# A change to a kernel

A Trainium2 kernel in raw Bass. Each change is traced through the code before it is run; then its result is given, and at the end why.

## The inputs

From the reference program:

~~~python
D_MODEL = 1024
BATCH = 1
SEQ = 1024
DEPTH = 1
HEAD_DIM = 64
RET_HEADS = 8
NSA_Q_HEADS = 8
NSA_KV_HEADS = 2
NSA_GROUP = NSA_Q_HEADS // NSA_KV_HEADS
RET_WIDTH = RET_HEADS * HEAD_DIM
NSA_WIDTH = NSA_Q_HEADS * HEAD_DIM
MIX_WIDTH = RET_WIDTH + NSA_WIDTH
KV_WIDTH = NSA_KV_HEADS * HEAD_DIM
RET_CHUNK = 128
RET_THETA = 10000.0
ROPE_THETA = 500000.0
ROPE_DIM = HEAD_DIM // 4
CMP_BLOCK = 32
CMP_STRIDE = 16
CMP_HIDDEN = 256
SEL_BLOCK = 64
SEL_TOPK = 16
WINDOW = 512
NSA_QBLOCK = 64
N_BRANCH = 3
D_FF = 2816
CONV_WIDTH = 3
PLE_DIM = 256
EPS = 1e-6
IN_SIZES = [RET_WIDTH, RET_WIDTH, RET_WIDTH, RET_WIDTH,
            NSA_WIDTH,
            KV_WIDTH, KV_WIDTH, KV_WIDTH, KV_WIDTH, KV_WIDTH, KV_WIDTH,
            NSA_Q_HEADS * N_BRANCH]
IN_WIDTH = int(sum(IN_SIZES))
IN_SPLITS = [int(v) for v in np.cumsum(IN_SIZES)[:-1]]
kernel_name = 'hymba_retnet_nsa_convffn_ple'
_drawn_inputs = setup_inputs
def setup_inputs(seed: int = 0) -> dict:
    key = jax.random.key(seed)
    ks = jax.random.split(key, 24)
    nrm = lambda k, shape, s: jax.random.normal(k, shape, jnp.float32) * s
    L = DEPTH
    inp = {}
    inp['x'] = nrm(ks[0], (BATCH, SEQ, D_MODEL), 1.0)
    inp['p'] = nrm(ks[1], (DEPTH, BATCH, SEQ, PLE_DIM), 1.0)
    offset = jax.random.randint(ks[2], (BATCH, 1), 0, 4096, dtype=jnp.int32)
    inp['positions'] = offset + jnp.arange(SEQ, dtype=jnp.int32)[None, :]
    inp['norm_mix_w'] = 1.0 + nrm(ks[3], (L, D_MODEL), 0.02)
    inp['w_in'] = nrm(ks[4], (L, D_MODEL, IN_WIDTH), D_MODEL ** -0.5)
    inp['ret_gn_w'] = 1.0 + nrm(ks[5], (L, RET_WIDTH), 0.02)
    inp['cmp_pos'] = nrm(ks[6], (L, CMP_BLOCK, HEAD_DIM), 0.02)
    inp['cmp_k_w1'] = nrm(ks[7], (L, CMP_BLOCK * HEAD_DIM, CMP_HIDDEN), (CMP_BLOCK * HEAD_DIM) ** -0.5)
    inp['cmp_k_w2'] = nrm(ks[8], (L, CMP_HIDDEN, HEAD_DIM), CMP_HIDDEN ** -0.5)
    inp['cmp_v_w1'] = nrm(ks[9], (L, CMP_BLOCK * HEAD_DIM, CMP_HIDDEN), (CMP_BLOCK * HEAD_DIM) ** -0.5)
    inp['cmp_v_w2'] = nrm(ks[10], (L, CMP_HIDDEN, HEAD_DIM), CMP_HIDDEN ** -0.5)
    inp['w_out'] = nrm(ks[11], (L, MIX_WIDTH, D_MODEL), MIX_WIDTH ** -0.5)
    inp['norm_ffn_w'] = 1.0 + nrm(ks[12], (L, D_MODEL), 0.02)
    inp['ffn_w_up'] = nrm(ks[13], (L, D_MODEL, 2 * D_FF), D_MODEL ** -0.5)
    inp['ffn_conv_w'] = nrm(ks[14], (L, CONV_WIDTH, D_FF), CONV_WIDTH ** -0.5)
    inp['ffn_conv_b'] = nrm(ks[15], (L, D_FF), 0.01)
    inp['ffn_w_down'] = nrm(ks[16], (L, D_FF, D_MODEL), D_FF ** -0.5)
    inp['ple_w'] = nrm(ks[17], (L, PLE_DIM, D_MODEL), PLE_DIM ** -0.5)
    inp['ple_gate_w'] = nrm(ks[18], (L, D_MODEL, D_MODEL), D_MODEL ** -0.5)
    inp['final_norm_w'] = 1.0 + nrm(ks[19], (D_MODEL,), 0.02)
    return inp
def setup_inputs(seed=0):
    import zlib
    import numpy as np
    out = dict(_drawn_inputs(seed))
    spreads = {}
    factors = {'norm_mix_w': 3.512,
     'ret_gn_w': 6.956,
     'cmp_pos': 57.99,
     'norm_ffn_w': 11.945,
     'ffn_conv_b': 32.301,
     'final_norm_w': 22.845,
     'p': 8.0,
     'ple_w': 8.0,
     'ple_gate_w': 8.0}
    for name, (base, spread) in spreads.items():
        noise = np.random.default_rng([zlib.crc32(name.encode()), seed]).standard_normal(out[name].shape)
        drawn = base * np.exp(spread * noise) if base else spread * noise
        out[name] = __import__('jax').numpy.asarray(drawn.astype(out[name].dtype))
    for name, factor in factors.items():
        out[name] = (out[name] * factor).astype(out[name].dtype)
    return out
~~~

## The kernel

This version passes the check below. Parts that the changes do not touch are left out, as marked.

~~~python
from contextlib import ExitStack
import numpy as np
import concourse.bass as bass
from concourse import mybir
ALU = mybir.AluOpType
ACT = mybir.ActivationFunctionType
AX_X = mybir.AxisListType.X
F32 = mybir.dt.float32
F32R = mybir.dt.float32r
BF16 = mybir.dt.bfloat16
I32 = mybir.dt.int32
P = 128
S = 1024
D = 1024
NT = S // P
NK = D // P
HD = 64
RH = 8
QH = 8
G = 2
RG = QH // G
CMP_BLOCK, CMP_STRIDE, CMP_HID = 32, 16, 256
NCMP = (S - CMP_BLOCK) // CMP_STRIDE + 1
CJ = CMP_BLOCK // 2
# ... lines 25 to 33 left out
CH = 512
CW = [CH] * 6 + [2 * P + 3 * QH]
NCH = len(CW)
ROPE_R, ROPE_N = HD // 2, HD // 8
NA = ROPE_R + ROPE_N
PI_IN = 3.1415925
MAGIC = 1.5 * 2.0 ** 23
DBG = {}
C_ID = 0
# ... lines 43 to 49 left out
C_INV = C_CD + RH
C_HALF = C_INV + NA
C_N = C_HALF + NT
# ... lines 53 to 69 left out
    for at, half, theta in ((0, ROPE_R, 10000.0), (ROPE_R, ROPE_N, 500000.0)):
# ... lines 71 to 81 left out
class Region:
    def __init__(self, nc, at):
        self.nc, self.at = nc, at
    def put(self, name, shape, dt):
        size = {BF16: 2}.get(dt, 4) * int(np.prod(shape[1:]))
        t = self.nc.alloc_sbuf_tensor_at(name, shape, dt, offset=self.at)
        self.at += (size + 127) // 128 * 128
        return t
def build(nc, xt, x, pt, pos, cst_d, wmix_d, wffn_d, gnw, w_in, cpos, ck_w1, ck_w2, cv_w1, cv_w2,
          w_out, w_up, conv_d, w_down, ple_w, ple_gw, fnw, out):
    proj_d = nc.dram_tensor("proj_d", [S, 6 * CH + 2 * P], F32, **DBG).ap()
    reto_d = nc.dram_tensor("reto_d", [S, RH * HD], F32, **DBG).ap()
    ctx = ExitStack()
    with ctx:
        def sem(name):
            return ctx.enter_context(nc.semaphore(name))
        def sems(name, n):
            return [sem(f"{name}{i}") for i in range(n)]
        ps = ctx.enter_context(nc.psum_tensor("ps", [P, 8, 512], F32))
        base = Region(nc, 16512 + 64)
        cst = base.put("cst", [P, C_N], F32)
        ident_r = base.put("ident_r", [P, P], F32R)
# ... lines 104 to 107 left out
        ident_f = cst[:, C_ID:C_ID + P]
        diag_b, far_b = masks_b[:, 0:P], masks_b[:, P:2 * P]
        cmp_b = masks_b[:, 2 * P:].rearrange("p (t n) -> p t n", t=NT)
        START = base.at
        r1 = Region(nc, START)
        xth = r1.put("xth", [P, NK, S], F32R)
        xtl = r1.put("xtl", [P, NK, S], F32R)
# ... lines 115 to 126 stand in the diff
        ret_at = r1.at
        r = Region(nc, ret_at)
        rin = r.put("rin", [P, 4, CH], F32)
        q2_at = r.at
# ... lines 131 to 135 left out
        vh_at = r.at
# ... lines 137 to 143 left out
        stl = r.put("stl", [P, 4, P], F32R)
        stf = r.put("stf", [P, RH, HD], F32)
# ... lines 146 to 151 stand in the diff
        gst = r.put("gst", [P, 4, RH], F32)
        r = Region(nc, ret_at)
        xraw = r.put("xraw", [P, NK, S], F32)
        xsq = r.put("xsq", [P, 2, CH], F32)
        xacc = r.put("xacc", [P, S], F32)
        assert r.at <= r1.at + 44 * 1024
        r = Region(nc, ret_at)
# ... lines 159 to 166 left out
        a = Region(nc, START)
        nsah = a.put("nsah", [P, 4, S], F32R)
        nsal = a.put("nsal", [P, 4, S], F32R)
        reth = a.put("reth", [P, 4, S], F32R)
        retl = a.put("retl", [P, 4, S], F32R)
        OUT_AT = a.at
# ... lines 173 to 182 stand in the diff
        NPT = 2
        pth = a.put("pth", [P, NPT, 512], F32R)
# ... lines 185 to 211 stand in the diff
        NOW = NK
        OW_PLACE = (3, 4, 5, 0, 1, 2, 6, 7)
        owh, owl, owraw = [], [], []
        for i in range(NOW):
            o = Region(nc, LATE_AT + OW_PLACE[i] * 8 * CH * 2)
            owh.append(o.put(f"owh{i}", [P, 2, CH], F32R))
            owraw.append(nc.alloc_sbuf_tensor_at(f"owraw{i}", [P, 2, CH], F32, offset=o.at))
# ... lines 219 to 223 left out
        htl = f.put("htl", [P, NK, S], F32R)
        assert f.at == OUT_AT
        f = Region(nc, LATE_AT)
# ... lines 227 to 229 left out
        WD_AT = f.at
# ... lines 231 to 239 stand in the diff
        ffh = f.put("ffh", [P, 2, S], F32R)
        ffl = f.put("ffl", [P, 2, S], F32R)
        assert f.at >= OW_END
# ... lines 243 to 284 left out
        xt_in, w_in_s = sems("xt_in", NK), sems("w_in", RR)
        cst_r = sem("cst_r")
        xh_done, sq_done, xl_done = sem("xh_done"), sem("sq_done"), sem("xl_done")
        acc_done, ss_done, ms_done, rstd_done = sem("acc_done"), sem("ss_done"), sem("ms_done"), sem("rstd_done")
        red_done, sin_done = sem("red_done"), sem("sin_done")
        wh_done, wl_done, w_used = sem("wh_done"), sem("wl_done"), sem("w_used")
        pj_done, act_ev, dve_rd, dve_st = sem("pj_done"), sem("act_ev"), sem("dve_rd"), sem("dve_st")
# ... lines 292 to 298 left out
        tq_done, tk_done, qt_done, ks_done, kx_done = sem("tq_done"), sem("tk_done"), sem("qt_done"), sem("ks_done"), sem("kx_done")
        sc_done, sd_done, sth_done, stl_done = sem("sc_done"), sem("sd_done"), sem("sth_done"), sem("stl_done")
        cr_done, kv_done, in_done = sem("cr_done"), sem("kv_done"), sem("in_done")
        st_done, sh_done, sl_done = sem("st_done"), sem("sh_done"), sem("sl_done")
        oread, osub_done, osq_done, var_done, orstd_done, oout_done = (
            sem("oread"), sem("osub_done"), sem("osq_done"), sem("var_done"), sem("orstd_done"), sem("oout_done"))
        reto_s = sem("reto_s")
        NS = NCH * NT
# ... lines 307 to 309 left out
        def act_steps(s):
            return sum(u // NT in ACT_CH for u in range(s))
        def copy_steps(s):
            return sum(u // NT in (4, 5) for u in range(s))
        def stored(eng, s):
            eng.wait_ge(store_s[s % NST], 16 * (s // NST + 1))
# ... lines 316 to 331 left out
        def ret_slots(s, k, table):
            m = s * NK + k - RET0
            for r in (m // RSLOTS - 1, m // RSLOTS):
# ... lines 335 to 346 stand in the diff
        qk_done, nb_done, exp_done, norm_done, pv_done = (
            sem("qk_done"), sem("nb_done"), sem("exp_done"), sem("norm_done"), sem("pv_done"))
        swap_done, csum_done, nsah_done, nsal_done = sem("swap_done"), sem("csum_done"), sem("nsah_done"), sem("nsal_done")
# ... lines 350 to 353 left out
        wu_in, wd_in, taps_in = sems("wu_in", 2), sem("wd_in"), sems("taps_in", 2)
        wuh_done, wul_done, wdh_done, wdl_done = sem("wuh_done"), sem("wul_done"), sem("wdh_done"), sem("wdl_done")
        up_g, up_v, gate_ev, tap_done, conv_done, silu_done = (
            sem("up_g"), sem("up_v"), sem("gate_ev"), sem("tap_done"), sem("conv_done"), sem("silu_done"))
# ... lines 358 to 364 stand in the diff
        frs_done, fin_done = sem("frs_done"), sem("fin_done")
        out_s = sems("out_s", 2)
        NV = NT * G
# ... lines 368 to 440 left out
        def bc(ap, shape):
            return ap.to_broadcast(shape)
        block = ctx.enter_context(nc.Block())
        @block.sync
        def _(sp):
# ... lines 446 to 452 left out
            def load_x(half, k):
                if half:
                    sp.wait_ge(xt_in[k], 16)
                tok = slice(half * CH, (half + 1) * CH)
                sp.dma_start(xraw[:, k, tok], xt[k * P:(k + 1) * P, tok]).then_inc(xt_in[k], 16)
# ... lines 458 to 467 left out
            for k in range(3, NK):
# ... lines 469 to 471 left out
                if k == 4:
                    sp.dma_start(cst[:], cst_d).then_inc(cst_in, 16)
            for k in range(NK):
                load_x(1, k)
# ... lines 476 to 498 stand in the diff
                t, g_ = divmod(v, G)
                at = 4 * CH + g_ * RG * HD
                sp.dma_start(aqr[:, v % 2], proj_d[t * P:(t + 1) * P, at:at + RG * HD]).then_inc(aqr_in[v % 2], 16)
            def load_ret(t):
# ... lines 503 to 509 stand in the diff
            def load_ow(i):
                half, k = divmod(2 * i, NK)
                sp.dma_start(owraw[i][:], w_out[k * P:(k + 2) * P, half * CH:(half + 1) * CH].rearrange("(a p) n -> p a n", p=P)) \
                    .then_inc(xt_in[i], 16)
            sp.wait_ge(tr_full, turns_of["turn_p", NV - 2, len(key_tiles(NV - 2)) - 1] + 1)
            for i in range(3):
                load_ow(i)
            sp.wait_ge(qk_done, 2 * RG * NV)
            sp.dma_start(h[:], x.rearrange("(t p) d -> p t d", p=P)).then_inc(h_in, 16)
            sp.wait_ge(pv_done, len(outs_of))
            for i in range(3, NOW):
                load_ow(i)
            sp.dma_start(wfb[:], wffn_d.partition_broadcast(P)).then_inc(wfb_in, 16)
            def ffn_load(f, u, q, first):
                for i in range(2):
                    if first:
                        sp.wait_ge(exp_done, 2 * RG * NV)
# ... lines 527 to 537 left out
                sp.dma_start(taps[:, u], conv_d[bass.ds(f, 1)].rearrange("o p n -> p (o n)")).then_inc(taps_in[u], 16)
# ... lines 539 to 543 left out
            sp.dma_start(pwraw[:], ple_w.rearrange("(k p) n -> p k n", p=P)).then_inc(pw_in, 16)
# ... lines 545 to 617 left out
        def _(act):
# ... lines 619 to 644 left out
            def evac(s):
# ... lines 646 to 652 left out
                src, dst, by = ps[:, proj_bank(s), :], stage[:, s % NST, :], rstd[:, t:t + 1]
# ... lines 654 to 689 left out
            def qt_copy(r, f):
# ... lines 691 to 696 left out
                nc.scalar.activation(qt[:].rearrange("p a d -> p (a d)"), ps[:, 2, :], ACT.Copy).then_inc(qt_done, 1)
            def kx_copy(r, f):
                n = 2 * r + f
                act.wait_ge(ks_done, n + 1)
# ... lines 701 to 703 left out
                nc.scalar.activation(kx[0:HD], ks[HD:P].bitcast(F32), ACT.Copy).then_inc(kx_done, 1)
            def st_high(r, f):
                n = 2 * r + f
                act.wait_ge(sd_done, n + 1)
                if n:
                    act.wait_ge(in_done, n)
                nc.scalar.activation(sth[:], sd[:], ACT.Copy).then_inc(sth_done, 1)
            def state_high(r):
                if r == NT - 1:
                    return
                act.wait_ge(st_done, r + 1)
                if r:
                    act.wait_ge(cr_done, 2 * r)
                nc.scalar.activation(sh[:], stf[:], ACT.Copy).then_inc(sh_done, 1)
# ... lines 718 to 723 stand in the diff
                     41: [(o_square, ())]}
            for s in range(NS + 1):
                for k in range(NK):
                    if k == 0 and s >= 1:
                        evac(s - 1)
# ... lines 729 to 760 stand in the diff
                if v:
                    act.wait_ge(tr_full, turns_of["turn_q", v - 1] + 1)
                nc.scalar.activation(aq2[:, :, 0], aqr[:, v % 2].rearrange("p (r d) -> p r d", r=RG), ACT.Copy,
                                     scale=SCALE).then_inc(aqh_done, 1)
            def q_turned(st):
                v = st[1]
                act.wait_ge(tr_full, turns_of[st] + 1)
                if v >= 2:
                    act.wait_ge(qk_done, 2 * RG * (v - 1))
                nc.scalar.activation(aqt[:, v % 2], ps[:, turn_bank(st), :], ACT.Copy).then_inc(tr_h, 1)
            def exponentials(v, i):
                n, t = 2 * RG * v + i, v // G
                r_, br = divmod(i, 2)
# ... lines 774 to 788 left out
            def p_high(st):
# ... lines 790 to 795 left out
                nc.scalar.activation(to, ps[0:w, turn_bank(st), :], ACT.Copy).then_inc(tr_h, 1)
            def ret_high(st):
                t = st[1]
                act.wait_ge(tr_full, turns_of[st] + 1)
                nc.scalar.activation(reth[:, :, t * P:(t + 1) * P], ps[:, turn_bank(st), :].rearrange("p (k n) -> p k n", k=4),
                                     ACT.Copy).then_inc(tr_h, 1)
            def ow_high(i):
                ow_in(act, i)
                nc.scalar.activation(owh[i][:], owraw[i][:], ACT.Copy).then_inc(owh_done, 1)
            def swap(st):
# ... lines 806 to 810 left out
                c_ = comb[:, 0].rearrange("p (a n) -> p a n", a=2)
                nc.scalar.activation(c_[0:HD], o_[HD:P, :, 0], ACT.Copy)
                nc.scalar.activation(c_[HD:P], o_[0:HD, :, 1], ACT.Copy).then_inc(swap_done, 1)
            def nsa_high(st):
                v = st[1]
                t, g_ = divmod(v, G)
# ... lines 817 to 824 stand in the diff
                     "sum": swap, "combine": nsa_high}.get(st[0], skip)(st)
                if n < 2 * RG * NV:
                    exponentials(*divmod(n, 2 * RG))
# ... lines 828 to 834 left out
            def ht_high(t):
                for q in range(2):
                    e = 2 * t + q
                    act.wait_ge(ht_full, e + 1)
                    nc.scalar.activation(hth[:, 4 * q:4 * q + 4, t * P:(t + 1) * P],
                                         ps[:, ht_bank(e), :].rearrange("p (k n) -> p k n", k=4), ACT.Copy).then_inc(ht_h, 1)
            def wu_high(f, u, first):
                for i in range(2):
# ... lines 843 to 845 left out
                    nc.scalar.activation(wuh[u][:, i * 4:i * 4 + 4], wuraw[:, i], ACT.Copy).then_inc(wuh_done, 1)
# ... lines 847 to 868 left out
            def ffn_act(f, u, q, first, last=False):
# ... lines 870 to 883 left out
                nc.scalar.activation(act_[:], gate[:, 2:S + 2], ACT.Identity, scale=taps[:, u, 2:3],
                                     bias=taps[:, u, 3:4]).then_inc(tap_done, 1)
# ... lines 886 to 935 left out
        def _(pe):
# ... lines 937 to 941 left out
            def transpose_r(out, in_):
                return nc.tensor.transpose(out.bitcast(F32R), in_, ident_r[:])
# ... lines 944 to 1016 left out
            def state_sum(r, hd):
                if r == NT - 1:
                    return
                if hd == 0:
                    pe.wait_ge(kdl_done, r + 1)
                    pe.wait_ge(vl_done, r + 1)
                    if r:
                        pe.wait_ge(st_done, r)
# ... lines 1025 to 1029 left out
            def intra(r, f, i):
                if i == 0:
                    pe.wait_ge(stl_done, 2 * r + f + 1)
                    pe.wait_ge(vl_done, r + 1)
                    if f == 0 and r:
                        pe.wait_ge(oread, r)
                hd = 4 * f + i
# ... lines 1037 to 1042 stand in the diff
                    table[13 * f + at].append((fn, (f,)))
                for at, fn in ((9, scores), (11, cross)):
# ... lines 1045 to 1048 left out
            for hd, at in enumerate((6, 7, 8, 13, 14, 19, 20, 21)):
# ... lines 1050 to 1063 left out
            pe.wait_ge(cst_r, 1)
            for s in range(NT, NS):
# ... lines 1066 to 1112 stand in the diff
                    if turn_list[n][0] == "turn_q" or whole(turn_list[n]):
                        pe.wait_ge(tr_h, n + 1)
# ... lines 1115 to 1149 left out
            def p_turn(st):
                v, j = st[1:]
                br, _, at, w = key_tiles(v)[j]
                pe.wait_ge(norm_done, 2 * RG * (v + 1) - (br == 0))
# ... lines 1154 to 1157 left out
            def pv(st):
                v, j = st[1:]
                tiles = key_tiles(v)
                br, kt, _, w = tiles[j]
                turn, g_ = ("turn_p", v, j), v % G
                at = place_of[turn]
                if whole(turn):
                    pe.wait_ge(tr_h, turns_of[turn] + 1)
                else:
# ... lines 1167 to 1172 stand in the diff
                if whole(turn):
                    mm = nc.tensor.matmul(out_, vals.bitcast(F32), ptw[0:w, at], start=first, stop=last)
# ... lines 1175 to 1178 left out
            def ret_turn(st):
                t = st[1]
                pe.wait_ge(aro_in[t % 2], 16 * (t // 2 + 1))
                turn_free(st)
# ... lines 1183 to 1189 stand in the diff
                    {"turn_q": q_turn, "turn_p": p_turn, "output": pv, "turn_ret": ret_turn}.get(st[0], skip)(st)
                if n + 1 < 2 * RG * NV:
                    qk(*divmod(n + 1, 2 * RG))
            def out_product(n, k):
                t, half = UNITS[n]
                tok = slice(t * P, (t + 1) * P)
# ... lines 1196 to 1351 left out
        def _(dve):
# ... lines 1353 to 1434 left out
            def evac(s):
# ... lines 1436 to 1443 left out
                src, dst = ps[:, proj_bank(s), :], stage[:, s % NST, :]
# ... lines 1445 to 1526 left out
            def o_var(r):
                dve.wait_ge(osq_done, r + 1)
                chain(nc.vector.reduce_sum(gst[:, 0], osq[:], AX_X))
                nc.vector.tensor_scalar(gst[:, 2], gst[:, 0], 1.0 / HD, EPS, ALU.mult, ALU.add).then_inc(var_done, 1)
            def o_out(r):
                dve.wait_ge(orstd_done, r + 1)
                dve.wait_ge(rin_s[3], 16 * (r + 1))
                if r:
                    dve.wait_ge(reto_s, 16 * r)
# ... lines 1536 to 1544 left out
            for s in range(NS + 1):
                for k in range(NK):
                    if k == 0 and s >= 1:
                        evac(s - 1)
# ... lines 1549 to 1588 stand in the diff
                nc.vector.scalar_tensor_tensor(aq2[:, :, 1], aqr[:, v % 2].rearrange("p (r d) -> p r d", r=RG), SCALE,
                                               aq2[:, :, 0].bitcast(F32), ALU.mult, ALU.subtract).then_inc(aql_done, 1)
            def row_max(v, i):
                n, t, br = 2 * RG * v + i, v // G, i % 2
                dve.wait_ge(qk_done, n + 1)
                m = n % 4
                s_ = ps[:, 2 * br:2 * br + 2, :].rearrange("p a n -> p (a n)")
# ... lines 1596 to 1631 left out
            def ret_low(st):
# ... lines 1633 to 1635 left out
                low(retl[:, :, tok], ps[:, turn_bank(st), :].rearrange("p (k n) -> p k n", k=4), reth[:, :, tok]).then_inc(tr_l, 1)
            def add_parts(st):
                v = st[1]
                dve.wait_ge(swap_done, v + 1)
                if v:
                    dve.wait_ge(nsal_done, v)
                o_ = ps[:, 7, :].rearrange("p (a b n) -> p a b n", a=2, b=2)
                c_ = comb[:].rearrange("p c (a n) -> p c a n", a=2)
                nc.vector.tensor_tensor(c_[0:HD, 1], o_[0:HD, :, 0], c_[0:HD, 0], ALU.add)
                nc.vector.tensor_tensor(c_[HD:P, 1], o_[HD:P, :, 1], c_[HD:P, 0], ALU.add).then_inc(csum_done, 1)
            def nsa_low(st):
                v = st[1]
                t, g_ = divmod(v, G)
                c_ = comb[:].rearrange("p c (a n) -> p c a n", a=2)
                dve.wait_ge(nsah_done, v + 1)
                tok = slice(t * P, (t + 1) * P)
                low(nsal[:, 2 * g_:2 * g_ + 2, tok], c_[:, 1], nsah[:, 2 * g_:2 * g_ + 2, tok]).then_inc(nsal_done, 1)
# ... lines 1653 to 1659 stand in the diff
                due = 0 <= behind < RG * NV
                if n < 2 * RG * NV:
                    row_max(*divmod(n, 2 * RG))
                if n % 2 == 0 and due:
                    guarded = guard_sum(*divmod(behind, RG))
                    inverted = invert_sum(*divmod(behind, RG), guarded)
# ... lines 1666 to 1675 left out
            def stream_ms(t):
                dve.wait_ge(hsq_done, t + 1)
                nc.vector.tensor_scalar(hst[:, 1, t:t + 1], hst[:, 0, t:t + 1], 1.0 / D, EPS, ALU.mult, ALU.add).then_inc(hms_done, 1)
# ... lines 1679 to 1796 left out
def laid_out(i):
# ... lines 1798 to 1810 left out
    return dict(
# ... lines 1812 to 1814 left out
        cv_w1=c(f["cmp_v_w1"][0]), cv_w2=c(f["cmp_v_w2"][0]), w_out=c(f["w_out"][0]), w_up=c(up), conv_d=c(conv),
# ... lines 1816 to 1828 left out
~~~

## The check

Each version is built for the chip and then run in the instruction-level simulator with its race detector on. The run must end, and the outputs must be finite and agree with the reference within bounds. A version can fail by a data race, a semaphore race, a deadlock, NaN or inf, wrong values, a read of memory that it has not written, or a refusal by the build. The simulator fills memory that was never written with NaN and refuses most reads of bytes that still belong to an earlier tile.

## Change 1, to the kernel above

~~~diff
--- before.py
+++ after.py
@@ -115,12 +115,16 @@
         RW, RR = 13, 3
         wh = r1.put("wh", [P, RW, CH], F32R)
         wl = r1.put("wl", [P, RW, CH], F32R)
+        wraw_at = r1.at
         wraw = r1.put("wraw", [P, RR, CH], F32)
         NST = 3
+        stage_at = r1.at
         stage = r1.put("stage", [P, NST, CH], F32)
+        rop_at = r1.at
         ropa = r1.put("ropa", [P, CH], F32)
         ropb = r1.put("ropb", [P, CH], F32)
         tab = r1.put("tab", [P, 4, NT, NA], F32)
+        rstd_at = r1.at
         rstd = r1.put("rstd", [P, NT], F32)
         ms = r1.put("ms", [P, NT], F32)
         gnb = r1.put("gnb", [P, RH * HD], F32)
@@ -146,6 +150,7 @@
         stt = r.put("stt", [P, RH, HD], F32)
         sh = r.put("sh", [P, RH, HD], F32R)
         sl = r.put("sl", [P, RH, HD], F32R)
+        oc_at = r.at
         oc = r.put("oc", [P, RH, HD], F32)
         osq = r.put("osq", [P, RH, HD], F32)
         oout = r.put("oout", [P, RH, HD], F32)
@@ -173,10 +178,8 @@
         aks = a.put("aks", [P, 2, G, S], F32R)
         akx = a.put("akx", [P, 2, G, S], F32R)
         av2 = a.put("av2", [P, 2, NT, G, 2 * HD], F32R)
-        cks = a.put("cks", [P, G * NCMP + 2], F32R)
-        ckx = a.put("ckx", [P, G * NCMP + 2], F32R)
-        cv2 = a.put("cv2", [NCMP, G, 2 * HD], F32R)
         aro = a.put("aro", [P, 2, RH * HD], F32)
+        aqr = a.put("aqr", [P, 2, RG * HD], F32)
         PROB_AT = a.at
         NPR = S + (WIN_T + 1) * P + HD
         prob = a.put("prob", [P, 2, RG, NPR], F32)
@@ -185,27 +188,43 @@
         ptl = a.put("ptl", [P, NPT, 512], F32R)
         NPW = 2
         ptw = a.put("ptw", [P, NPW, 512], F32)
-        aqr = a.put("aqr", [P, 2, RG * HD], F32)
+        comb = a.put("comb", [P, 2, 2 * P], F32)
+        AQ_AT = a.at
         aq2 = a.put("aq2", [P, RG, 2, HD], F32R)
         aqt = a.put("aqt", [P, 2, 512], F32R)
-        comb = a.put("comb", [P, 2, 2 * P], F32)
+        cks = a.put("cks", [P, G * NCMP + 2], F32R)
+        ckx = a.put("ckx", [P, G * NCMP + 2], F32R)
+        cv2 = a.put("cv2", [NCMP, G, 2 * HD], F32R)
         mx = a.put("mx", [P, 4, 2], F32)
         nb = a.put("nb", [P, 4, 2], F32)
         den = a.put("den", [P, 4, 3], F32)
         rd = a.put("rd", [P, 4, 3], F32)
         assert a.at <= 229344, a.at
-        kraw = nc.alloc_sbuf_tensor_at("kraw", [P, NT, 4, P], F32, offset=q2_at)
+        NPAIR = S // P // 2
         vraw = nc.alloc_sbuf_tensor_at("vraw", [P, NT, 2, P], F32, offset=ret_at)
-        assert q2_at + NT * 4 * P * 4 <= vh_at and ret_at + NT * 2 * P * 4 <= q2_at
-        b = Region(nc, q2_at + NT * 4 * P * 4)
-        kspl = b.put("kspl", [P, 2, NT, G, 2, HD], F32R)
-        b = Region(nc, START)
-        cw1 = b.put("cw1", [P, 2, CJ, CMP_HID], F32)
-        cb = b.put("cb", [P, 2, CJ, G * NCMP], F32)
+        assert ret_at + NT * 2 * P * 4 <= q2_at
+        b = Region(nc, q2_at)
+        ksraw = b.put("ksraw", [P, NT, 2, P], F32)
+        cvraw = nc.alloc_sbuf_tensor_at("cvraw", [P, 2, NPAIR, G, 2, HD], F32, offset=b.at)
+        kspl = b.put("kspl", [P, 2, NT, G, 3, HD], F32R)
+        assert b.at <= AQ_AT and b.at <= oc_at
+        xw = nc.alloc_sbuf_tensor_at("xw", [P, 2 * NK, S], F32, offset=START)
+        KTW = 2 * HD + 2
+        b = Region(nc, rop_at)
+        kT = b.put("kT", [P, 2, 8, KTW], F32)
+        assert b.at <= rstd_at
+        b = Region(nc, wraw_at + 2 * RG * HD * 4)
         chidT = b.put("chidT", [P, 2, 2, G * NCMP], F32)
         cw2 = b.put("cw2", [P, 2, 2, HD], F32)
         cposb = b.put("cposb", [P, CJ], F32)
-        c2 = b.put("c2", [G * NCMP, 2 * HD], F32R)
+        hb = b.put("hb", [P, 2, 2], F32)
+        warm = b.put("warm", [P, 2], F32)
+        assert b.at <= stage_at
+        c2 = nc.alloc_sbuf_tensor_at("c2", [G * NCMP, 3 * HD], F32R, offset=rop_at + 8448)
+        assert rop_at + 8448 + 3 * HD * 4 <= rstd_at
+        def cw1(i, j, half):
+            at = j % 2 * CMP_HID + half * P
+            return xw[:, i * NK + j // 2, at:at + P]
         o = Region(nc, OUT_AT)
         h = o.put("h", [P, NT, D], F32)
         LATE_AT = o.at
@@ -231,9 +250,9 @@
         wdraw = f.put("wdraw", [P, D], F32)
         wdh = f.put("wdh", [P, 2, D], F32R)
         wdl = f.put("wdl", [P, 2, D], F32R)
-        taps = f.put("taps", [P, 2, 4], F32)
         GATE_AT = f.at
         gate = f.put("gate", [P, S + 2], F32)
+        taps = f.put("taps", [P, 2, 4], F32)
         act_ = f.put("act_", [P, S], F32)
         FFA_AT = f.at
         ffa = f.put("ffa", [P, S], F32)
@@ -335,12 +354,18 @@
                 if 0 <= r < NT:
                     for fn, args in table.get(m - RSLOTS * r, ()):
                         fn(r, *args)
-        kraw_in, vraw_in, cpos_in, comp_in = sem("kraw_in"), sem("vraw_in"), sem("cpos_in"), sems("comp_in", 2)
-        kt_done, cb_done, hid_done, gelu_done = sem("kt_done"), sem("cb_done"), sem("hid_done"), sem("gelu_done")
+        cvraw_in, ksraw_in, vraw_in, cpos_in, comp_in = sem("cvraw_in"), sem("ksraw_in"), sem("vraw_in"), sem("cpos_in"), sems("comp_in", 2)
+        kt_done, hid_done, gelu_done = sem("kt_done"), sem("hid_done"), sem("gelu_done")
+        kT_done, KT0, pos_done, POS0, hb_done, HB0 = xh_done, 2 * NK, ss_done, 2, sin_done, 2
         ck_done, ckh_done, ckl_done, ckt_done, cks_done, ckx_done = (
             sem("ck_done"), sem("ckh_done"), sem("ckl_done"), sem("ckt_done"), sem("cks_done"), sem("ckx_done"))
-        kh_done, kl_done, kk_done, aks_done, akx_done, akx2_done = (
-            sem("kh_done"), sem("kl_done"), sem("kk_done"), sem("aks_done"), sem("akx_done"), sem("akx2_done"))
+        cv_done, CV0, cvh_done, CVH0, cvl_done, CVL0 = acc_done, 2 * NK, xl_done, 2 * NK, rstd_done, 2
+        kh_done, khx_done, kl_done, kk_done, aks_done, akx_done = (
+            sem("kh_done"), sem("khx_done"), sem("kl_done"), sem("kk_done"), sem("aks_done"), sem("akx_done"))
+        KT_STEP = NS - 2
+        KSTEPS = [(br, g_, q4) for br in range(2) for g_ in range(G) for q4 in range(2)]
+        def kk_bank(e):
+            return 2 if e % 2 == 0 else 5
         aqr_in, aro_in = sems("aqr_in", 2), sems("aro_in", 2)
         aqh_done, aql_done = sem("aqh_done"), sem("aql_done")
         tr_full, tr_h, tr_l = sem("tr_full"), sem("tr_h"), sem("tr_l")
@@ -358,7 +383,7 @@
         ffa_done, ffh_done, ffl_done, dn_done, dn_add = sem("ffa_done"), sem("ffh_done"), sem("ffl_done"), sem("dn_done"), sem("dn_add")
         conv_mid = sem("conv_mid")
         gwh_done, gwl_done = sem("gwh_done"), sem("gwl_done")
-        pw_in, pe_in, PART0, gw_in, GW0 = comp_in[0], comp_in[1], 32, xt_in, 48
+        pw_in, pe_in, PART0, gw_in, GW0 = comp_in[0], comp_in[1], 48, xt_in, 48
         gt_full, gt_h, gt_l = sem("gt_full"), sem("gt_h"), sem("gt_l")
         pg_done, sig_done, pmul_done, pg_add = sem("pg_done"), sem("sig_done"), sem("pmul_done"), sem("pg_add")
         fsq_done, FSQ0, fms_done, FMS0 = sq_done, 2 * NK, ms_done, 2
@@ -476,23 +501,31 @@
             sp.dma_start(gnb[:], gnw.partition_broadcast(P)).then_inc(cst_in, 16)
             for j in range(NK, NCH * NK):
                 load_slice(j)
-            sp.wait_ge(tk_done, 2 * NT)
-            sp.wait_ge(tq_done, 2 * NT)
+            sp.wait_ge(wl_done, NCH * NK)
+            sp.dma_start(cposb[:], cpos).then_inc(cpos_in, 16)
+            for i in range(2):
+                sp.dma_start(cw2[:, i], (ck_w2, cv_w2)[i].rearrange("(j p) n -> p j n", p=P)).then_inc(comp_in[i], 16)
             sp.wait_ge(kd_done, NT)
             sp.wait_ge(kv_done, NT - 1)
             for s in range(6 * NT - NST, 6 * NT):
                 stored(sp, s)
-            part = lambda c, n: proj_d[:, c * CH:c * CH + n * P].rearrange("(t p) (a c) -> p t a c", p=P, a=n)
-            sp.dma_start(kraw[:], part(5, 4)).then_inc(kraw_in, 16)
-            sp.wait_ge(pj_done, NS)
-            sp.dma_start(cposb[:], cpos).then_inc(cpos_in, 16)
-            for i in range(2):
-                sp.dma_start(cw1[:, i], (ck_w1, cv_w1)[i].rearrange("(j p) n -> p j n", p=P)).then_inc(comp_in[i], 16)
-                sp.dma_start(cw2[:, i], (ck_w2, cv_w2)[i].rearrange("(j p) n -> p j n", p=P)).then_inc(comp_in[i], 16)
-            for s in range(NS - NST, NS):
-                stored(sp, s)
-            sp.wait_ge(reto_s, 16 * NT)
-            sp.dma_start(vraw[:], part(6, 2)).then_inc(vraw_in, 16)
+            for i, col in enumerate((0, 3)):
+                at = 5 * CH + col * P
+                for g_ in range(G):
+                    for b_ in range(2):
+                        src = proj_d[:, at + g_ * HD:at + (g_ + 1) * HD].rearrange("(t p b) d -> b p t d", p=P, b=2)[b_]
+                        sp.dma_start(cvraw[:, i, :, g_, b_], src).then_inc(cvraw_in, 16)
+            def load_cw1(i):
+                for b_ in range(2):
+                    sp.dma_start(xw[:, i * NK:(i + 1) * NK, b_ * CMP_HID:(b_ + 1) * CMP_HID],
+                                 (ck_w1, cv_w1)[i].rearrange("(r b p) n -> b p r n", p=P, b=2)[b_]).then_inc(comp_in[i], 16)
+            part = lambda c, at, n: proj_d[:, c * CH + at * P:c * CH + (at + n) * P].rearrange("(t p) (a c) -> p t a c", p=P, a=n)
+            sp.wait_ge(pj_done, 6 * NT + NT // 2)
+            load_cw1(0)
+            sp.wait_ge(tk_done, 2 * NT)
+            sp.wait_ge(tq_done, 2 * NT)
+            sp.dma_start(ksraw[:], part(5, 1, 2)).then_inc(ksraw_in, 16)
+            load_cw1(1)
             def load_q(v):
                 if v >= 2:
                     sp.wait_ge(aql_done, v - 1)
@@ -503,7 +536,14 @@
                 if t >= 2:
                     sp.wait_ge(tr_full, turns_of["turn_ret", t - 2] + 1)
                 sp.dma_start(aro[:, t % 2], reto_d[t * P:(t + 1) * P, :]).then_inc(aro_in[t % 2], 16)
-            for v in range(NV):
+            load_q(0)
+            load_q(1)
+            for s in range(NS - NST, NS):
+                stored(sp, s)
+            sp.wait_ge(reto_s, 16 * NT)
+            sp.dma_start(vraw[:], part(6, 0, 2)).then_inc(vraw_in, 16)
+            load_ret(0)
+            for v in range(2, NV):
                 load_q(v)
                 if v % 2 == 0:
                     load_ret(v // 2)
@@ -718,6 +758,12 @@
             def o_square(r):
                 act.wait_ge(osub_done, r + 1)
                 nc.scalar.activation(osq[:], oc[:], ACT.Square).then_inc(osq_done, 1)
+            def kT_copy(i):
+                act.wait_ge(kt_done, i + 1)
+                for g_ in range(G):
+                    ins = nc.scalar.activation(kT[:, i, :, g_ * HD:(g_ + 1) * HD],
+                                               ps[:, 2 + 2 * i + g_, :].rearrange("p (m b) -> p b m", b=8), ACT.Copy)
+                ins.then_inc(kT_done, 1)
             table = {0: [(q_high, ())], 1: [(k_high, ())], 2: [(v_high, ())], 3: [(kd_high, ())],
                      5: [(qt_copy, (0,))], 7: [(kx_copy, (0,))], 12: [(st_high, (0,))],
                      18: [(qt_copy, (1,))], 20: [(kx_copy, (1,))], 24: [(st_high, (1,))], 26: [(state_high, ())],
@@ -729,32 +775,28 @@
                     if s < NS and (j := slice_at(s, k)) is not None:
                         split_w(j)
                     ret_slots(s, k, table)
+                    if s == KT_STEP and k in (1, 5):
+                        kT_copy(k // 4)
             act.wait_ge(in_done, 2 * NT)
-            act.wait_ge(kraw_in, 16)
+            act.wait_ge(ksraw_in, 16)
             gd = lambda ap: ap.rearrange("p t (g d) -> p t g d", g=G)
             for i in range(2):
-                nc.scalar.activation(kspl[:, i, :, :, 0], gd(kraw[:, :, 1 + i]), ACT.Copy).then_inc(kh_done, 1)
-            for e in range(8):
-                br, g_, q4 = e // 4, e // 2 % 2, e % 2
+                nc.scalar.activation(kspl[:, i, :, :, 0], gd(ksraw[:, :, i]), ACT.Copy).then_inc(kh_done, 1)
+            for i in range(2):
+                nc.scalar.activation(kspl[:, i, :, :, 2], gd(ksraw[:, :, i]), ACT.Copy).then_inc(khx_done, 1)
+            nc.scalar.activation(warm[:, 0:1], cst[:, C_HALF:C_HALF + 1], ACT.Gelu_apprx_tanh)
+            def gelu(i):
+                act.wait_ge(hb_done, HB0 + i + 1)
+                for half in range(2):
+                    at = half * (KTW - 1)
+                    src = ps[:, 6 + i, at:at + 2 * HD].rearrange("p (g n) -> p g n", g=G)[:, :, 0:NCMP]
+                    ins = nc.scalar.activation(chidT[:, i, half].rearrange("p (g n) -> p g n", g=G), src, ACT.Gelu_apprx_tanh,
+                                               bias=hb[:, i, half:half + 1])
+                ins.then_inc(gelu_done, 1)
+            def k_copy(e):
+                br, g_, q4 = KSTEPS[e]
                 act.wait_ge(kk_done, e + 1)
-                nc.scalar.activation(aks[:, br, g_, q4 * 512:(q4 + 1) * 512], ps[:, 4 + e % 2, :], ACT.Copy).then_inc(aks_done, 1)
-                act.wait_ge(aks_done, e + 1)
-                nc.scalar.activation(akx[HD:P, br, g_, q4 * 512:(q4 + 1) * 512],
-                                     aks[0:HD, br, g_, q4 * 512:(q4 + 1) * 512].bitcast(F32), ACT.Copy).then_inc(akx_done, 1)
-            act.wait_ge(vraw_in, 16)
-            for i in range(2):
-                nc.scalar.activation(av2[:, i, :, :, 0:HD], gd(vraw[:, :, i]), ACT.Copy).then_inc(kh_done, 1)
-            for i in range(2):
-                act.wait_ge(hid_done, i + 1)
-                nc.scalar.activation(chidT[:, i].rearrange("p b n -> p (b n)"), ps[:, 6 + i, 0:2 * G * NCMP], ACT.Gelu_apprx_tanh) \
-                    .then_inc(gelu_done, 1)
-            act.wait_ge(ck_done, 1)
-            nc.scalar.activation(c2[:, 0:HD], ps[0:G * NCMP, 1, 0:HD], ACT.Copy)
-            nc.scalar.activation(cv2[:, :, 0:HD], ps[0:NCMP, 1, P:2 * P].rearrange("p (g d) -> p g d", g=G), ACT.Copy) \
-                .then_inc(ckh_done, 1)
-            act.wait_ge(cks_done, 1)
-            nc.scalar.activation(ckx[HD:P], cks[0:HD].bitcast(F32), ACT.Copy)
-            nc.scalar.activation(ckx[0:HD], cks[HD:P].bitcast(F32), ACT.Copy).then_inc(ckx_done, 1)
+                nc.scalar.activation(aks[:, br, g_, q4 * 512:(q4 + 1) * 512], ps[:, kk_bank(e), :], ACT.Copy).then_inc(aks_done, 1)
             def q_split_high(st):
                 v = st[1]
                 act.wait_ge(aqr_in[v % 2], 16 * (v // 2 + 1))
@@ -817,8 +859,28 @@
                 act.wait_ge(csum_done, v + 1)
                 nc.scalar.activation(nsah[:, 2 * g_:2 * g_ + 2, t * P:(t + 1) * P],
                                      comb[:, 1].rearrange("p (a n) -> p a n", a=2), ACT.Copy).then_inc(nsah_done, 1)
+            gelu(0)
+            act.wait_ge(ck_done, 1)
+            for part in (0, 2):
+                ins = nc.scalar.activation(c2[:, part * HD:(part + 1) * HD], ps[0:G * NCMP, 1, 0:HD], ACT.Copy)
+            ins.then_inc(ckh_done, 1)
             q_split_high(("split_q", 0))
+            act.wait_ge(vraw_in, 16)
+            for i in range(2):
+                nc.scalar.activation(av2[:, i, :, :, 0:HD], gd(vraw[:, :, i]), ACT.Copy).then_inc(kh_done, 1)
+            gelu(1)
+            nc.scalar.activation(warm[:, 1:2], cst[:, C_HALF:C_HALF + 1], ACT.Exp)
+            act.wait_ge(ckt_done, 1)
+            nc.scalar.activation(ckx[:, 0:G * NCMP], ps[:, 0, 2 * P:2 * P + G * NCMP], ACT.Copy).then_inc(ckx_done, 1)
+            for e in range(5):
+                k_copy(e)
+            act.wait_ge(cv_done, CV0 + 1)
+            nc.scalar.activation(cv2[:, :, 0:HD], ps[0:NCMP, 1, P:2 * P].rearrange("p (g d) -> p g d", g=G), ACT.Copy) \
+                .then_inc(cvh_done, 1)
+            k_copy(5)
             q_turned(("turn_q", 0))
+            for e in range(6, 8):
+                k_copy(e)
             for n, slot in enumerate(slots):
                 for st in slot:
                     {"split_q": q_split_high, "turn_q": q_turned, "turn_p": p_high, "turn_ret": ret_high,
@@ -1037,6 +1099,20 @@
                 _, mm = product(ps[:, 7, hd * HD:(hd + 1) * HD], (sth[:, i], stl[:, i]), (vh[:, hd], vl[:, hd]), True, True)
                 if i == 3:
                     mm.then_inc(in_done, 1)
+            def transpose_f(out, in_, n=P):
+                return nc.tensor.transpose(out, in_, ident_f[0:n, 0:n])
+            def turn_kc(i):
+                if i == 0:
+                    pe.wait_ge(qt_done, 2 * NT)
+                    pe.wait_ge(ks_done, 2 * NT)
+                else:
+                    pe.wait_ge(sd_done, 2 * NT)
+                    pe.wait_ge(st_done, NT - 1)
+                pe.wait_ge(cvraw_in, 128)
+                for g_ in range(G):
+                    for q in range(NPAIR):
+                        mm = transpose_f(ps[:, 2 + 2 * i + g_, q * P:(q + 1) * P], cvraw[:, i, q, g_].rearrange("p b d -> p (b d)"))
+                mm.then_inc(kt_done, 1)
             table = {m: [] for m in range(RSLOTS)}
             for f in range(2):
                 for at, fn in ((4, turn_q), (5, turn_k)):
@@ -1066,47 +1142,54 @@
                 for k in range(NK):
                     project(s, k)
                     ret_slots(s, k, table)
-            def transpose_f(out, in_, n=P):
-                return nc.tensor.transpose(out, in_, ident_f[0:n, 0:n])
-            pe.wait_ge(kraw_in, 16)
-            pe.wait_ge(act_ev, act_steps(NS))
-            pe.wait_ge(oread, NT)
-            for i, col in enumerate((0, 3)):
-                for t in range(NT):
-                    mm = transpose_f(ps[:, 2 * i + t // 4, t % 4 * P:(t % 4 + 1) * P], kraw[:, t, col])
-                mm.then_inc(kt_done, 1)
-            for e in range(8):
-                br, g_, q4 = e // 4, e // 2 % 2, e % 2
-                pe.wait_ge(kl_done, 1 + br)
+                    if s == KT_STEP and k in (0, 4):
+                        turn_kc(k // 4)
+            def compress(i, half):
+                if half == 0:
+                    pe.wait_ge(comp_in[i], 48)
+                    pe.wait_ge(kT_done, KT0 + i + 1)
+                for j in range(CJ):
+                    at = j // 8
+                    mm = nc.tensor.matmul(ps[:, 6 + i, half * (KTW - 1):(half + 1) * (KTW - 1)], cw1(i, j, half),
+                                          kT[:, i, j % 8, at:at + KTW - 1], start=(j == 0), stop=(j == CJ - 1))
+                if half:
+                    mm.then_inc(hid_done, 1)
+            def k_turn(e):
+                br, g_, q4 = KSTEPS[e]
+                pe.wait_ge(kl_done, br + 1)
+                pe.wait_ge(khx_done, br + 1)
                 if e >= 2:
                     pe.wait_ge(aks_done, e - 1)
-                for i in range(4):
-                    mm = transpose_r(ps[:, 4 + e % 2, i * P:(i + 1) * P],
-                                     kspl[:, br, 4 * q4 + i, g_].rearrange("p a d -> p (a d)"))
+                    pe.wait_ge(akx_done, e - 1)
+                for x in range(2):
+                    for i in range(4):
+                        mm = transpose_r(ps[:, kk_bank(e) + x, i * P:(i + 1) * P],
+                                         kspl[:, br, 4 * q4 + i, g_, x:x + 2].rearrange("p a d -> p (a d)"))
                 mm.then_inc(kk_done, 1)
-            for i in range(2):
-                pe.wait_ge(comp_in[i], 32)
-                pe.wait_ge(cb_done, i + 1)
-                for half in range(2):
-                    for j in range(CJ):
-                        mm = nc.tensor.matmul(ps[:, 6 + i, half * G * NCMP:(half + 1) * G * NCMP],
-                                              cw1[:, i, j, half * P:(half + 1) * P], cb[:, i, j],
-                                              start=(j == 0), stop=(j == CJ - 1))
-                mm.then_inc(hid_done, 1)
+            pe.wait_ge(oread, NT)
+            pe.wait_ge(pos_done, POS0 + 1)
+            compress(0, 0)
+            compress(0, 1)
+            compress(1, 0)
+            pe.wait_ge(act_ev, act_steps(NS))
+            pe.wait_ge(gelu_done, 1)
+            for j in range(2):
+                mm = nc.tensor.matmul(ps[0:G * NCMP, 1, 0:HD], chidT[:, 0, j], cw2[:, 0, j], start=(j == 0), stop=(j == 1))
+            mm.then_inc(ck_done, 1)
+            compress(1, 1)
+            pe.wait_ge(ckl_done, 1)
+            for x in range(2):
+                mm = nc.tensor.transpose(ps[:, 0, x * 2 * P:x * 2 * P + G * NCMP].bitcast(F32R), c2[:, x * HD:(x + 2) * HD],
+                                         ident_r[0:G * NCMP, 0:G * NCMP])
+            mm.then_inc(ckt_done, 1)
+            for e in range(4):
+                k_turn(e)
             pe.wait_ge(gelu_done, 2)
-            for j in range(2):
-                nc.tensor.matmul(ps[0:G * NCMP, 1, 0:HD], chidT[:, 0, j], cw2[:, 0, j], start=(j == 0), stop=(j == 1))
             for g_ in range(G):
                 for j in range(2):
                     mm = nc.tensor.matmul(ps[0:NCMP, 1, P + g_ * HD:P + (g_ + 1) * HD],
                                           chidT[:, 1, j, g_ * NCMP:(g_ + 1) * NCMP], cw2[:, 1, j], start=(j == 0), stop=(j == 1))
-            mm.then_inc(ck_done, 1)
-            pe.wait_ge(ckl_done, 1)
-            nc.tensor.transpose(ps[:, 2, 0:G * NCMP].bitcast(F32R), c2[:], ident_r[0:G * NCMP, 0:G * NCMP]).then_inc(ckt_done, 1)
-            pe.wait_ge(ckx_done, 1)
-            pe.wait_ge(akx_done, 8)
-            pe.wait_ge(akx2_done, 8)
-            pe.wait_ge(kl_done, 4)
+            mm.then_inc(cv_done, 1)
             def turn_free(st):
                 n = turns_of[st] - NTR
                 if n >= 0:
@@ -1167,6 +1250,9 @@
                     pe.wait_ge(tr_l, low_of(turns_of[turn] + 1))
                 if j == 0 and v:
                     pe.wait_ge(csum_done, v)
+                elif j == 0:
+                    pe.wait_ge(kl_done, 4)
+                    pe.wait_ge(cvl_done, CVL0 + 1)
                 vals = cv2[:, g_] if br == 2 else av2[:, br, kt, g_]
                 out_ = ps[:, 7, :]
                 first, last = j == 0, j == len(tiles) - 1
@@ -1183,7 +1269,15 @@
                 for k in range(4):
                     mm = transpose_f(ps[:, turn_bank(st), k * P:(k + 1) * P], aro[:, t % 2, k * P:(k + 1) * P])
                 mm.then_inc(tr_full, 1)
+            for e in range(4, 6):
+                k_turn(e)
             q_turn(("turn_q", 0))
+            for e in range(6, 8):
+                k_turn(e)
+            pe.wait_ge(cks_done, 1)
+            pe.wait_ge(ckx_done, 1)
+            pe.wait_ge(aks_done, 8)
+            pe.wait_ge(akx_done, 8)
             qk(0, 0)
             for n, slot in enumerate(slots):
                 for st in slot:
@@ -1549,40 +1643,25 @@
                     if s < NS and (j := slice_at(s, k)) is not None:
                         split_w(j)
                     ret_slots(s, k, table)
+                    if s == 6 * NT + 3 and k == 0:
+                        dve.wait_ge(cpos_in, 16)
+                        for i in range(2):
+                            ins = nc.vector.tensor_copy(kT[:, i, :, 2 * HD:], cposb[:].rearrange("p (b j) -> p j b", b=2))
+                        ins.then_inc(pos_done, 1)
             def low(out_, full, high):
                 return nc.vector.tensor_tensor(out_, full, high.bitcast(F32), ALU.subtract)
-            dve.wait_ge(kraw_in, 16)
             gd = lambda ap: ap.rearrange("p t (g d) -> p t g d", g=G)
             for i in range(2):
                 dve.wait_ge(kh_done, i + 1)
-                low(kspl[:, i, :, :, 1], gd(kraw[:, :, 1 + i]), kspl[:, i, :, :, 0]).then_inc(kl_done, 1)
-            dve.wait_ge(cpos_in, 16)
-            for i in range(2):
-                dve.wait_ge(kt_done, i + 1)
-                for g_ in range(G):
-                    src = ps[g_ * HD:(g_ + 1) * HD, 2 * i:2 * i + 2, :].rearrange("p a (m b c) -> p (a m) b c", b=8, c=2)
-                    for par in range(2):
-                        for q in range(2):
-                            half = slice(par * HD, (par + 1) * HD)
-                            ins = nc.vector.tensor_tensor(
-                                cb[half, i, q * 8:(q + 1) * 8, g_ * NCMP:(g_ + 1) * NCMP],
-                                src[:, q:q + NCMP, :, par].rearrange("p m b -> p b m"),
-                                bc(cposb[half, q * 8:(q + 1) * 8].rearrange("p (b o) -> p b o", o=1), [HD, 8, NCMP]), ALU.add)
-                ins.then_inc(cb_done, 1)
-            for e in range(8):
-                br, g_, q4 = e // 4, e // 2 % 2, e % 2
-                dve.wait_ge(aks_done, e + 1)
-                nc.vector.tensor_copy(akx[0:HD, br, g_, q4 * 512:(q4 + 1) * 512],
-                                      aks[HD:P, br, g_, q4 * 512:(q4 + 1) * 512].bitcast(F32)).then_inc(akx2_done, 1)
-            for i in range(2):
-                dve.wait_ge(kh_done, 3 + i)
-                low(av2[:, i, :, :, HD:], gd(vraw[:, :, i]), av2[:, i, :, :, 0:HD]).then_inc(kl_done, 1)
-            dve.wait_ge(ckh_done, 1)
-            low(c2[:, HD:], ps[0:G * NCMP, 1, 0:HD], c2[:, 0:HD])
-            low(cv2[:, :, HD:], ps[0:NCMP, 1, P:2 * P].rearrange("p (g d) -> p g d", g=G), cv2[:, :, 0:HD]).then_inc(ckl_done, 1)
-            dve.wait_ge(ckt_done, 1)
-            nc.vector.memset(cks[:, G * NCMP:].bitcast(F32), 0.0)
-            nc.vector.tensor_copy(cks[:, 0:G * NCMP], ps[:, 2, 0:G * NCMP]).then_inc(cks_done, 1)
+                low(kspl[:, i, :, :, 1], gd(ksraw[:, :, i]), kspl[:, i, :, :, 0]).then_inc(kl_done, 1)
+            def hidden_bias(i):
+                dve.wait_ge(hid_done, i + 1)
+                src = ps[:, 6 + i, 0:2 * (KTW - 1)].rearrange("p (b n) -> p b n", b=2)[:, :, KTW - 2]
+                nc.vector.tensor_copy(hb[:, i], src).then_inc(hb_done, 1)
+            def k_swapped(e):
+                br, g_, q4 = KSTEPS[e]
+                dve.wait_ge(kk_done, e + 1)
+                nc.vector.tensor_copy(akx[:, br, g_, q4 * 512:(q4 + 1) * 512], ps[:, kk_bank(e) + 1, :]).then_inc(akx_done, 1)
             def q_split_low(st):
                 v = st[1]
                 dve.wait_ge(aqh_done, v + 1)
@@ -1653,7 +1732,24 @@
             def ow_low(i):
                 dve.wait_ge(owh_done, i + 1)
                 low(owl[i][:], owraw[i][:], owh[i][:]).then_inc(owl_done, 1)
+            hidden_bias(0)
+            dve.wait_ge(ckh_done, 1)
+            low(c2[:, HD:2 * HD], ps[0:G * NCMP, 1, 0:HD], c2[:, 0:HD]).then_inc(ckl_done, 1)
             q_split_low(("split_q", 0))
+            for i in range(2):
+                dve.wait_ge(kh_done, 3 + i)
+                low(av2[:, i, :, :, HD:], gd(vraw[:, :, i]), av2[:, i, :, :, 0:HD]).then_inc(kl_done, 1)
+            hidden_bias(1)
+            dve.wait_ge(ckt_done, 1)
+            for c_ in (cks, ckx):
+                nc.vector.memset(c_[:, G * NCMP:].bitcast(F32), 0.0)
+            nc.vector.tensor_copy(cks[:, 0:G * NCMP], ps[:, 0, 0:G * NCMP]).then_inc(cks_done, 1)
+            for e in range(5):
+                k_swapped(e)
+            dve.wait_ge(cvh_done, CVH0 + 1)
+            low(cv2[:, :, HD:], ps[0:NCMP, 1, P:2 * P].rearrange("p (g d) -> p g d", g=G), cv2[:, :, 0:HD]).then_inc(cvl_done, 1)
+            for e in range(5, 8):
+                k_swapped(e)
             for n, slot in enumerate(slots):
                 lows = [st for st in slot if st[0] in ("turn_p", "turn_ret") and not whole(st)]
                 behind = n // 2 - 1
~~~

### Trace

1. Hunks in order.
   - Region bookmarks `wraw_at`, `stage_at`, `rop_at`, `rstd_at`, `oc_at`.
   - `aqr` swaps places with `cks/ckx/cv2`, and `comb` moves before `AQ_AT`.
   - `cvraw`, `ksraw`, a three-part `kspl`, `xw`, `kT` and a three-part `c2` are laid over dead buffers.
   - `taps` moves behind `gate`.
   - Semaphores are reused with bases (`xh_done`, `ss_done`, `sin_done`, `acc_done`, `xl_done`, `rstd_done`).
   - SP loads are reordered.
   - ACT gets `kT_copy`, a biased gelu and `k_copy`.
   - PE gets `turn_kc` inside the projection loop, `compress` and `k_turn`.
   - DVE gets the `kT` position columns, `hidden_bias` and `k_swapped`.

2. Space. From START, `xth`, `xtl`, `wh`, `wl` take 32768+32768+26624+26624 = 118784, which is `wraw_at`. On the other side, 65536+3·16384+4096 = 118784, so `aqr` is exactly wraw slot 0, and the small buffers start 2048 further on. They need 2048+1024+128+128+128 = 3456, so they end at 5504 of 6144. `ropa`, `ropb`, `tab` take 2048+2048+5120 = 9216. `kT` takes 2·8·130·4 = 8320, and `c2` ends at 8448+768 = 9216, exactly the bound. The swap of 2048 for 2048 leaves `PROB_AT` and the total unchanged.

3. Does `cw1` overwrite activations that projection still reads? `load_cw1(0)` waits `pj_done` at 52 and writes columns 0..511 of each `xth` row. Steps 48..51 are token tiles 0..3, and steps 52..55 use tokens 512 and up. The second load does the same to `xtl`. Only half of each row is reused, and that half is dead.

4. Weight and token order. `cvraw` holds token 256t+2p+b. The transpose puts parity·64+d on partitions and token pair 128q+p on columns. `kT` splits a pair as 8m+b. For j=0 the operand is `kT[..., 0, 0:129]`; for j=9 it is row 1, columns 1..129; for j=15 row 7, columns 1..129. Thus block n gets pair 8n+j. `cw1` row r·256+b·128+p with j=2r+b agrees. Columns 128 and 129 hold `cposb` entries j and 8+j, so output column 128 is the positional bias. Columns 63 and 127 mix heads, but gelu takes only 0:NCMP. The values agree with the old addition before the product.

5. Counts. `cvraw_in` gets 8·16 = 128. `comp_in[i]` gets 16+32 = 48, and the later `PART0` is 48 too. Only full totals are waited for, as the Trainium skill's DMA page requires when DMAs in flight share a semaphore. The bases 16 and 2 stand on earlier increments that are mostly left out.

6. Aliases with retention. `cvraw` lies under `kspl`. ACT writes `kspl` after its own `kT_copy(1)`, which waits `kt_done` 2, hence after PE has read `cvraw`. The SP waits `kd_done`, `kv_done` precede `cvraw`, and `tk_done`, `tq_done` now precede `ksraw` but not `cvraw`. Which buffer lies in each half is left out, so this split cannot be confirmed.

7. Can `turn_kc` at s=54 deadlock? PE waits for `qt_done` 16 and, four slots later, `sd_done` 16. ACT must issue its last `qt_copy` before `kT_copy(0)` blocks. `RET0` and `RSLOTS` are left out, so the slots cannot be formed. SP reaches `cvraw` without needing `tk_done` or `turn_kc`, so no cycle appears in the printed lines. DVE's `cpos_in` wait at s=51 needs only `wl_done` 56.

8. Does `aq2` or `cks` hit retention output still in use? ACT passes `gelu(0)` only after `hidden_bias(0)`, which DVE issues after its last `o_out`. `cks` and `ckx` are written after `kh_done` 4 or `vraw_in`, both behind `reto_s` 16·NT. So the `oout` store has finished whatever the exact offsets.

9. PSUM for `k_turn`. Even e uses banks 2 and 3, odd e banks 5 and 6. Banks 2..5 were read by `kT_copy`, and `compress` waits both. Bank 6 was read by `gelu(0)`, and PE waits `gelu_done` 1 earlier. For e=2, `aks_done` and `akx_done` of 1 release banks 2 and 3; for e=7, 6 releases 5 and 6. ACT and DVE take separate banks. `turn_bank` is left out, so the bank of the `q_turn` between e=5 and e=6 is not shown.

10. Bank 1. `ck` waits `act_ev`. `cv` is written after `ckl_done`, so both earlier readers are finished. `qk` rewrites bank 0 from `qk(0,0)` on and bank 1 from t = 4 on, with no `cvl_done` wait of its own. On DVE the `cv2` low precedes `k_swapped(5..7)`, and on ACT the high precedes `k_copy(5)`; `akx_done` 8 and `aks_done` 8 therefore cover both. `pv` also waits `cvl_done` and `kl_done` 4.

11. Bank 0. ACT reads columns 256..381 for `ckx` and DVE reads 0..125 for `cks`, both after `ckt_done`. Does anything order them? No line does. The Trainium skill's PSUM page counts reads of one bank and quadrant by two engines at the same time as a collision. Here the bytes are disjoint and neither access writes.

12. Do the two meet in time? ACT's `gelu(1)` cannot start before `hidden_bias(1)` ends, and it has two activations plus the Exp `warm` before `ckx`. DVE goes from `hidden_bias(1)` to two tiny memsets and the 126-column copy. PE issues the transposes right behind `compress(1, 1)`, with `ckl_done` long met. DVE's read should therefore be over before ACT arrives. That is likely by timing but closed by no semaphore.

13. `k_turn` parts 0:2 are high, low and parts 1:3 low, high, which matches the old `aks` and `akx`. `khx_done` and `kl_done` guard them. `c2` uses the same form, and its pads in both `cks` and `ckx` get a memset before `cks_done`.

14. `taps`: SP is already past `pv_done`, waited before `load_ow(3)`, when it loads them, so `prob` is dead.

15. Weighing. No certain fault is found in the printed lines. The riskiest access is the unordered pair of reads of bank 0, which a strict order-based bank check would call a conflict; reads of disjoint bytes are no data race, and the schedule keeps them apart. Left-out retention slots and aliases are the second risk. The riskiest rewrite, a later `qk` on bank 1, is closed by `pe.wait_ge(akx_done, 8)`. A pass is forecast, with a bank conflict as the main alternative.

Verdict before the run: it passes the check (chance of passing: 60 in 100).

### Result

The version failed with a data race.

~~~text
PsumBankConflict: PSUM bank conflict (core 0): Activation READ(ps) and the earlier DVE READ(ps) both use PSUM bank 0, partitions 0-31, and nothing orders them: the earlier instruction is DVE instruction #498 and engine Activation is only synchronized with DVE instructions through #495.
Prior Instruction I-11482 : DVE TensorCopy out=[dt.float32r@cks_115_set:[[128, 128], [1, 126]]] in=[dt.float32@ps_set:[[4096, 128], [1, 126]]]  update:S[cks_done]++1
Current Instruction I-1572 : ACT Activation wait:S[ckt_done]>=1 out=[dt.float32r@ckx_116_set:[[128, 128], [1, 126]]] in=[dt.float32@ps_set+256:[[4096, 128], [1, 126]], 0, 1, 0] func=ActivationFunctionType.Copy  update:S[ckx_done]++1
~~~

## Trying a fix

Step 11 found this pair: DVE #498, the `cks` copy, and Activation's `ckx` copy both read bank 0 after `ckt_done`; Activation knows DVE only through #495. Step 12's timing is not an order, so Activation has to wait for `cks_done`.

~~~diff
--- before.py
+++ after.py
@@ -872,4 +872,5 @@
             nc.scalar.activation(warm[:, 1:2], cst[:, C_HALF:C_HALF + 1], ACT.Exp)
             act.wait_ge(ckt_done, 1)
+            act.wait_ge(cks_done, 1)
             nc.scalar.activation(ckx[:, 0:G * NCMP], ps[:, 0, 2 * P:2 * P + G * NCMP], ACT.Copy).then_inc(ckx_done, 1)
             for e in range(5):
~~~

`cks_done` rises with the DVE copy that reads bank 0, so the `ckx` read follows it. No cycle arises: what DVE needs before that copy, `hid_done`, `ckh_done`, `aqh_done`, `kh_done` 4 and `ckt_done`, comes from earlier ACT work or from PE. The `k_turn` reads already use separate banks and bank 1's reads are ordered. The remaining risk is a fault hidden behind this one, in the unprinted `turn_bank` or in the moved `taps`. Chance of passing: 77 in 100.

The patched version failed with a data race.

~~~text
RaceCondition: Single-core race (core 0)
WRITE(wfb_175) without proper synchronization with prior op READ(comb_112) which is DVE instruction #1236, but this WRITE is only synchronized with DVE instructions through #1234. The current op is SDMA packets on HWDGE queue of SP (qSPDynamicHW) engines 0,1,2,3,4,5,6,7,8,9,10,11,12,13,14,15 (#126 on engine 0).
Prior Instruction I-12767 : DVE TensorTensor wait:S[nsal_done]>=15 out=[dt.float32@comb_112_set+256:[[512, 64], [1, 256]]] in=[dt.float32@ps_set+3584:[[4096, 64], [256, 2], [1, 128]], dt.float32@comb_112_set:[[512, 64], [1, 256]]] op=AluOpType.add 
Current Instruction I-447 :  SP DMACopy out=[dt.float32@wfb_175_set:[[1024, 128], [1, 1024]]] in=[dt.float32@in_wffn_d_set:[[0, 128], [1, 1024]]] queue=qSPDynamicHW mode=Copy oob_is_err=True cce_op=AluOpType.bypass single_packet=False ant_dge_precooked=True  update:S[wfb_in]+=16
~~~

### A second try, on top of the first

The first fault, on bank 0, is gone and another now shows. SP's DMA into `wfb` overlaps `comb`, which DVE #1236 still reads; SP is ordered only through #1234. #1236 is the first add of `add_parts` for v = 15, as its wait for `nsal_done` 15 shows. The only wait in front of the load is `pv_done`, a count of products on PE; `swap`, `add_parts`, `nsa_high` and `nsa_low` come after it and all use `comb`. Change 1 moved `comb` in front of `AQ_AT`, which likely laid it under `wfb`. The load has to follow the last use of `comb`. That is `nsa_low`: it waits for `nsah_done`, so its `nsal_done` count of NV covers ACT's last read too. A wait at the load keeps the new layout.

~~~diff
--- before.py
+++ after.py
@@ -560,4 +560,5 @@
             for i in range(3, NOW):
                 load_ow(i)
+            sp.wait_ge(nsal_done, NV)
             sp.dma_start(wfb[:], wffn_d.partition_broadcast(P)).then_inc(wfb_in, 16)
             def ffn_load(f, u, q, first):
~~~

`nsal_done` gains one per v and reaches NV = 16 after the last `nsa_low`, so every use of `comb` precedes the load, and later SP loads, `taps` included, inherit the order. The attention slots take their inputs from loads issued earlier on SP, all `load_ow` calls among them, so no cycle shows in the printed lines. The remaining risk is another moved buffer under an unprinted feed-forward tile. Chance of passing: 80 in 100.

The patched version passed the check.

The passing run confirms both added waits together. They cure the two faults. ACT's `ckx` read now follows DVE's `cks` read, so those reads no longer overlap, and `wfb` and the later SP loads wait for the last `nsa_low`. The second try's "only wait" is false: `sp.wait_ge(qk_done, 2 * RG * NV)` also precedes the load. Where `pv_done` rises was a guess at left-out lines. The patched version was not run on a chip.

## Why change 1 failed

Two engines that access one PSUM bank and quadrant at the same time collide, read against read included, at disjoint columns as well; the Trainium skill's PSUM page has this rule. Before the change, only DVE copied the transposed `c2` out of PSUM, and ACT made `ckx` from `cks` in SBUF after `cks_done`.

The second fault rests on reuse of SBUF bytes: a DMA may write them only after the last use on every engine, and a count of PE's products orders neither ACT's nor DVE's later reads. Before the change `comb` stood behind `aqt`, so its old place likely protected it.

On a chip, overlap of the two bank reads would raise `PSUM_COLLISION` and mostly corrupt reads. ACT's two gelus and `warm` may keep the accesses apart there, but nothing guarantees it; not run.

The trace in hindsight. Step 11 found the pair, wrote "No line does", and cited the collision rule. It then softened it with "the bytes are disjoint and neither access writes". The rule turns on bank and quadrant, so neither point helps. Step 12 leaned on likely timing while granting that no semaphore closes it, and step 15 said "reads of disjoint bytes are no data race, and the schedule keeps them apart". The check fails such a pair as a data race, and no wait keeps the two apart.

Step 1 lists the move of `comb`, but no step follows it to the late loads: step 14 clears only `prob`, and only for `taps`. The second run shows the reuse by `wfb`.

Step 8 concludes that "the `oout` store has finished whatever the exact offsets". Its `reto_s` argument supports that for `cks` and `ckx`, not for `aq2`: ACT writes `aq2` before it waits for `vraw_in`, and that DVE has issued its last `o_out` does not show that the store is complete.

Step 4 says "Columns 63 and 127 mix heads". That holds for column 63; column 127 mixes the second head with the position column. `gelu` reads neither column, so the values stand.

To carry over. When two engines use one PSUM bank and quadrant, look for a wait, direct or through other engines, that orders their accesses, even if both only read disjoint columns; expected timing does not close it. When a buffer moves, check each later write over its new bytes against its last use on every engine, and its own first write against the last use of what lay there before.
